# Paired attention value banks, an accumulated weight term in the down projection, and earlier output gains

A Trainium2 kernel in Tile, reviewed for correctness before it was run.

## The reference

~~~python
import jax
import jax.numpy as jnp
from jax import lax
import numpy as np
D_MODEL = 1024
BATCH = 1
SEQ = 1024
DEPTH = 1
EPS = 1e-6
NEG_INF = -1e30
Q_BLOCK = 128
MLA_HEADS = 8
MLA_NOPE = 64
MLA_ROPE = 32
MLA_V = 64
MLA_Q_RANK = 384
MLA_KV_RANK = 256
ROPE_THETA = 10000.0
NSA_HEADS = 8
NSA_KV_HEADS = 2
NSA_REP = NSA_HEADS // NSA_KV_HEADS
NSA_DH = 64
L_CMP = 32
D_CMP = 16
CMP_HID = 128
L_SEL = 64
N_SEL = 16
W_WIN = 512
D_MIX = MLA_HEADS * MLA_V + NSA_HEADS * NSA_DH
NSA_KV = NSA_KV_HEADS * NSA_DH
D_IN = MLA_Q_RANK + MLA_KV_RANK + MLA_ROPE + NSA_HEADS * NSA_DH + 6 * NSA_KV + 3 * NSA_HEADS
D_FF = 2816
CONV_W = 3
kernel_name = 'mla_nsa_hybrid_convffn'
def rmsnorm(x, g):
    x32 = x.astype(jnp.float32)
    y = x32 * lax.rsqrt(jnp.mean(x32 * x32, axis=-1, keepdims=True) + EPS)
    return (y * g.astype(jnp.float32)).astype(x.dtype)
def alibi_slopes(n):
    return jnp.exp2(-8.0 * jnp.arange(1, n + 1, dtype=jnp.float32) / n)
def rope_tables(S, dim):
    inv = 1.0 / (ROPE_THETA ** (jnp.arange(0, dim, 2, dtype=jnp.float32) / dim))
    ang = jnp.arange(S, dtype=jnp.float32)[:, None] * inv[None, :]
    return jnp.cos(ang), jnp.sin(ang)
def apply_rope(x, cos, sin):
    x1, x2 = jnp.split(x, 2, axis=-1)
    c = cos.astype(x.dtype)
    s = sin.astype(x.dtype)
    return jnp.concatenate([x1 * c - x2 * s, x2 * c + x1 * s], axis=-1)
def mla_attention(c_q, c_kv, k_rope, q_norm, kv_norm, w_uq, w_ukv):
    B, S, _ = c_q.shape
    H = MLA_HEADS
    q = (rmsnorm(c_q, q_norm) @ w_uq).reshape(B, S, H, MLA_NOPE + MLA_ROPE)
    kv = (rmsnorm(c_kv, kv_norm) @ w_ukv).reshape(B, S, H, MLA_NOPE + MLA_V)
    q_nope, q_rope = q[..., :MLA_NOPE], q[..., MLA_NOPE:]
    k_nope, v = kv[..., :MLA_NOPE], kv[..., MLA_NOPE:]
    cos, sin = rope_tables(S, MLA_ROPE)
    q_rope = apply_rope(q_rope, cos[:, None, :], sin[:, None, :])
    k_rope = apply_rope(k_rope, cos, sin)
    scale = (MLA_NOPE + MLA_ROPE) ** -0.5
    nq = S // Q_BLOCK
    qn = q_nope.reshape(B, nq, Q_BLOCK, H, MLA_NOPE).transpose(1, 0, 2, 3, 4)
    qr = q_rope.reshape(B, nq, Q_BLOCK, H, MLA_ROPE).transpose(1, 0, 2, 3, 4)
    kpos = jnp.arange(S)
    def block(args):
        qn_b, qr_b, qb = args
        s = (jnp.einsum('bqhd,bkhd->bhqk', qn_b, k_nope)
             + jnp.einsum('bqhd,bkd->bhqk', qr_b, k_rope)).astype(jnp.float32) * scale
        qpos = qb * Q_BLOCK + jnp.arange(Q_BLOCK)
        s = jnp.where(kpos[None, :] <= qpos[:, None], s, NEG_INF)
        p = jax.nn.softmax(s, axis=-1).astype(v.dtype)
        return jnp.einsum('bhqk,bkhd->bqhd', p, v)
    o = lax.map(block, (qn, qr, jnp.arange(nq)))
    return o.transpose(1, 0, 2, 3, 4).reshape(B, S, H * MLA_V)
def nsa_attention(q, k_c, v_c, k_s, v_s, k_w, v_w, gates,
                  pos_k, pos_v, ck_w1, ck_w2, cv_w1, cv_w2):
    B, S, G, R, dh = q.shape
    dt = q.dtype
    slopes = alibi_slopes(NSA_HEADS).reshape(G, R)
    scale = dh ** -0.5
    t = jnp.arange(S)
    n_cmp = (S - L_CMP) // D_CMP + 1
    tok = jnp.arange(n_cmp)[:, None] * D_CMP + jnp.arange(L_CMP)[None, :]
    def compress(a, pos, w1, w2):
        blocks = a[:, tok] + pos[None, None, :, None, :]
        hid = jax.nn.gelu(jnp.einsum('bnlgd,lde->bnge', blocks, w1))
        return jnp.einsum('bnge,ed->bngd', hid, w2)
    kc = compress(k_c, pos_k, ck_w1, ck_w2)
    vc = compress(v_c, pos_v, cv_w1, cv_w2)
    blk_end = jnp.arange(n_cmp) * D_CMP + L_CMP - 1
    dist_c = t[:, None] - blk_end[None, :]
    mask_c = dist_c >= 0
    s_c = (jnp.einsum('bsgrd,bngd->bgrsn', q, kc).astype(jnp.float32) * scale
           - slopes[:, :, None, None] * dist_c.astype(jnp.float32))
    p_cmp = jax.nn.softmax(jnp.where(mask_c, s_c, NEG_INF), axis=-1) * mask_c
    o_cmp = jnp.einsum('bgrsn,bngd->bsgrd', p_cmp.astype(dt), vc)
    n_blk = S // L_SEL
    cs = jnp.arange(n_cmp) * D_CMP
    ss = jnp.arange(n_blk) * L_SEL
    overlap = ((cs[:, None] < ss[None, :] + L_SEL)
               & (cs[:, None] + L_CMP > ss[None, :])).astype(jnp.float32)
    imp = jnp.einsum('bgrsn,nj->bgsj', p_cmp, overlap)
    cur = (t // L_SEL)[:, None]
    j = jnp.arange(n_blk)[None, :]
    imp = jnp.where(j > cur, -jnp.inf, imp)
    imp = jnp.where((j == 0) | (j == cur) | (j == cur - 1), jnp.inf, imp)
    n_top = min(N_SEL, n_blk)
    _, idx = lax.top_k(imp, n_top)
    kb = k_s.reshape(B, n_blk, L_SEL, G, dh).transpose(0, 3, 1, 2, 4)
    vb = v_s.reshape(B, n_blk, L_SEL, G, dh).transpose(0, 3, 1, 2, 4)
    nq = S // Q_BLOCK
    q_ch = q.reshape(B, nq, Q_BLOCK, G, R, dh).transpose(1, 0, 2, 3, 4, 5)
    idx_ch = idx.reshape(B, G, nq, Q_BLOCK, n_top).transpose(2, 0, 1, 3, 4)
    bi = jnp.arange(B)[:, None, None, None]
    gi = jnp.arange(G)[None, :, None, None]
    def sel_block(args):
        q_b, idx_b, qb = args
        kg = kb[bi, gi, idx_b]
        vg = vb[bi, gi, idx_b]
        tq = qb * Q_BLOCK + jnp.arange(Q_BLOCK)
        kpos = idx_b[..., None] * L_SEL + jnp.arange(L_SEL)
        dist = (tq[None, None, :, None, None] - kpos)[:, :, None]
        s = (jnp.einsum('bqgrd,bgqnld->bgrqnl', q_b, kg).astype(jnp.float32) * scale
             - slopes[None, :, :, None, None, None] * dist.astype(jnp.float32))
        s = jnp.where(dist >= 0, s, NEG_INF).reshape(B, G, R, Q_BLOCK, n_top * L_SEL)
        p = jax.nn.softmax(s, axis=-1).reshape(B, G, R, Q_BLOCK, n_top, L_SEL).astype(dt)
        return jnp.einsum('bgrqnl,bgqnld->bqgrd', p, vg)
    o_sel = lax.map(sel_block, (q_ch, idx_ch, jnp.arange(nq)))
    o_sel = o_sel.transpose(1, 0, 2, 3, 4, 5).reshape(B, S, G, R, dh)
    n_prev = W_WIN // Q_BLOCK
    def bands(a):
        ap = jnp.pad(a, ((0, 0), (W_WIN, 0), (0, 0), (0, 0)))
        ap = ap.reshape(B, nq + n_prev, Q_BLOCK, G, dh)
        return jnp.concatenate([ap[:, i:i + nq] for i in range(n_prev + 1)], axis=2)
    kw = bands(k_w)
    vw = bands(v_w)
    qw = q.reshape(B, nq, Q_BLOCK, G, R, dh)
    tq = t.reshape(nq, Q_BLOCK)
    kpos = jnp.arange(nq)[:, None] * Q_BLOCK - W_WIN + jnp.arange((n_prev + 1) * Q_BLOCK)[None, :]
    dist_w = tq[:, :, None] - kpos[:, None, :]
    mask_w = (dist_w >= 0) & (dist_w < W_WIN) & (kpos[:, None, :] >= 0)
    s_w = (jnp.einsum('bnqgrd,bnkgd->bgrnqk', qw, kw).astype(jnp.float32) * scale
           - slopes[:, :, None, None, None] * dist_w.astype(jnp.float32))
    p_w = jax.nn.softmax(jnp.where(mask_w, s_w, NEG_INF), axis=-1).astype(dt)
    o_win = jnp.einsum('bgrnqk,bnkgd->bnqgrd', p_w, vw).reshape(B, S, G, R, dh)
    g = jax.nn.sigmoid(gates.astype(jnp.float32)).astype(dt)
    o = g[..., 0:1] * o_cmp + g[..., 1:2] * o_sel + g[..., 2:3] * o_win
    return o.reshape(B, S, G * R * dh)
def token_mixer(n, w_in, q_norm, kv_norm, w_uq, w_ukv, pos_k, pos_v,
                ck_w1, ck_w2, cv_w1, cv_w2, w_o):
    B, S, _ = n.shape
    z = n @ w_in
    sizes = [MLA_Q_RANK, MLA_KV_RANK, MLA_ROPE, NSA_HEADS * NSA_DH] + [NSA_KV] * 6 + [3 * NSA_HEADS]
    offs = [int(o) for o in np.cumsum(sizes)[:-1]]
    (c_q, c_kv, k_rope, q_n, kc, vc, ks, vs, kwin, vwin, gt) = jnp.split(z, offs, axis=-1)
    o_mla = mla_attention(c_q, c_kv, k_rope, q_norm, kv_norm, w_uq, w_ukv)
    G, R, dh = NSA_KV_HEADS, NSA_REP, NSA_DH
    kvs = (B, S, G, dh)
    o_nsa = nsa_attention(q_n.reshape(B, S, G, R, dh),
                          kc.reshape(kvs), vc.reshape(kvs), ks.reshape(kvs), vs.reshape(kvs),
                          kwin.reshape(kvs), vwin.reshape(kvs), gt.reshape(B, S, G, R, 3),
                          pos_k, pos_v, ck_w1, ck_w2, cv_w1, cv_w2)
    return jnp.concatenate([o_mla, o_nsa], axis=-1) @ w_o
def conv_ffn(x, norm_g, w_up, conv_w, conv_b, w_down):
    S = x.shape[1]
    h = rmsnorm(x, norm_g) @ w_up
    hp = jnp.pad(h, ((0, 0), (CONV_W - 1, 0), (0, 0)))
    hc = conv_b
    for i in range(CONV_W):
        hc = hc + hp[:, i:i + S] * conv_w[i]
    gate, up = jnp.split(hc, 2, axis=-1)
    return (jax.nn.silu(gate) * up) @ w_down
def setup_inputs(seed: int = 0) -> dict:
    key = jax.random.key(seed)
    ks = jax.random.split(key, 20)
    f32 = jnp.float32
    L = DEPTH
    def nrm(k, shape, fan_in):
        return jax.random.normal(k, shape, f32) * (fan_in ** -0.5)
    def gain(k, shape):
        return 1.0 + 0.01 * jax.random.normal(k, shape, f32)
    return {
        'x': jax.random.normal(ks[0], (BATCH, SEQ, D_MODEL), f32),
        'attn_norm': gain(ks[1], (L, D_MODEL)),
        'w_in': nrm(ks[2], (L, D_MODEL, D_IN), D_MODEL),
        'q_norm': gain(ks[3], (L, MLA_Q_RANK)),
        'kv_norm': gain(ks[4], (L, MLA_KV_RANK)),
        'w_uq': nrm(ks[5], (L, MLA_Q_RANK, MLA_HEADS * (MLA_NOPE + MLA_ROPE)), MLA_Q_RANK),
        'w_ukv': nrm(ks[6], (L, MLA_KV_RANK, MLA_HEADS * (MLA_NOPE + MLA_V)), MLA_KV_RANK),
        'cmp_pos_k': 0.1 * jax.random.normal(ks[7], (L, L_CMP, NSA_DH), f32),
        'cmp_pos_v': 0.1 * jax.random.normal(ks[8], (L, L_CMP, NSA_DH), f32),
        'cmp_k_w1': nrm(ks[9], (L, L_CMP, NSA_DH, CMP_HID), L_CMP * NSA_DH),
        'cmp_k_w2': nrm(ks[10], (L, CMP_HID, NSA_DH), CMP_HID),
        'cmp_v_w1': nrm(ks[11], (L, L_CMP, NSA_DH, CMP_HID), L_CMP * NSA_DH),
        'cmp_v_w2': nrm(ks[12], (L, CMP_HID, NSA_DH), CMP_HID),
        'w_o': nrm(ks[13], (L, D_MIX, D_MODEL), D_MIX),
        'ffn_norm': gain(ks[14], (L, D_MODEL)),
        'w_up': nrm(ks[15], (L, D_MODEL, 2 * D_FF), D_MODEL),
        'conv_w': nrm(ks[16], (L, CONV_W, 2 * D_FF), CONV_W),
        'conv_b': 0.01 * jax.random.normal(ks[17], (L, 2 * D_FF), f32),
        'w_down': nrm(ks[18], (L, D_FF, D_MODEL), D_FF),
        'final_norm': gain(ks[19], (D_MODEL,)),
    }
def reference(x, attn_norm, w_in, q_norm, kv_norm, w_uq, w_ukv, cmp_pos_k, cmp_pos_v,
              cmp_k_w1, cmp_k_w2, cmp_v_w1, cmp_v_w2, w_o, ffn_norm, w_up, conv_w,
              conv_b, w_down, final_norm):
    h = x
    for l in range(DEPTH):
        h = h + token_mixer(rmsnorm(h, attn_norm[l]), w_in[l], q_norm[l], kv_norm[l],
                            w_uq[l], w_ukv[l], cmp_pos_k[l], cmp_pos_v[l],
                            cmp_k_w1[l], cmp_k_w2[l], cmp_v_w1[l], cmp_v_w2[l], w_o[l])
        h = h + conv_ffn(h, ffn_norm[l], w_up[l], conv_w[l], conv_b[l], w_down[l])
    return rmsnorm(h, final_norm)
_drawn_inputs = setup_inputs
def setup_inputs(seed=0):
    import zlib
    import numpy as np
    out = dict(_drawn_inputs(seed))
    spreads = {}
    factors = {'attn_norm': 8.0,
     'q_norm': 8.0,
     'kv_norm': 8.0,
     'cmp_pos_k': 8.0,
     'ffn_norm': 32.247,
     'conv_b': 32.195,
     'final_norm': 32.258,
     'cmp_pos_v': 8.0}
    for name, (base, spread) in spreads.items():
        noise = np.random.default_rng([zlib.crc32(name.encode()), seed]).standard_normal(out[name].shape)
        drawn = base * np.exp(spread * noise) if base else spread * noise
        out[name] = jnp.asarray(drawn.astype(out[name].dtype))
    for name, factor in factors.items():
        out[name] = (out[name] * factor).astype(out[name].dtype)
    return out
~~~

## The kernel before

This version passed the check below.

Parts that the change does not touch are left out, as marked.

~~~python
from contextlib import ExitStack
import numpy as np
import concourse.bass as bass
import concourse.tile as tile
from concourse import mybir
from concourse._compat import with_exitstack
F32 = mybir.dt.float32
F32R = mybir.dt.float32r
AF = mybir.ActivationFunctionType
OP = mybir.AluOpType
AX = mybir.AxisListType.X
PSUM = bass.MemoryType.PSUM
DRAM = bass.MemoryType.DRAM
P = 128
T = 1024
DM = 1024
NQ = T // P
KD = DM // P
RANK_Q, RANK_KV = 384, 256
NF = 2816 // P
EPS = 1e-6
BIG = 1e30
TOP = 3e38
NCMP = 63
MLA_SCALE = 96 ** -0.5
SLOPES = [2.0 ** -(h + 1) for h in range(8)]
C_AN, C_QN, C_KVN, C_FN, C_ON = 0, 8, 11, 13, 21
C_CW, C_CB = 29, 29 + 3 * 2 * NF
C_PK = C_CB + 2 * NF
C_PV = C_PK + 32
C_QS = C_PV + 32
C_SL = C_QS + 4
NPRM = C_SL + 8
NS = 37
NW = 3
NT = 4
NH = 10
WARM = 8
RC, RR = (6, 0), (6, 2)
@with_exitstack
def body(ctx: ExitStack, tc: tile.TileContext, io, out):
    nc = tc.nc
    sb = ctx.enter_context(tc.tile_pool(name="sb", bufs=1))
    ps = ctx.enter_context(tc.tile_pool(name="ps", bufs=1, space=PSUM))
    dr = ctx.enter_context(tc.tile_pool(name="dr", bufs=1, space=DRAM))
    uid = [0]
    def nm(s):
        uid[0] += 1
        return f"{s}{uid[0]}"
    def big(shape, dt=F32, name="s"):
        return sb.tile(shape, dt, name=nm(name), tag="s", bufs=NS)
    def half(shape, dt=F32, name="h"):
        return sb.tile(shape, dt, name=nm(name), tag="h", bufs=NH)
    def const(shape, dt=F32, name="c"):
        return sb.tile(shape, dt, name=name, bufs=1)
    def wide(shape, dt=F32, name="wt"):
        return sb.tile(shape, dt, name=nm(name), tag="wt", bufs=NT)
    def small(shape, tag, bufs, dt=F32):
        return sb.tile(shape, dt, name=nm(tag), tag=tag, bufs=bufs)
    def psA():
        return ps.tile([P, 2, 512], F32, name=nm("A"), tag="A", bufs=2)
    def psB():
        return ps.tile([P, 512], F32, name=nm("B"), tag="B", bufs=3)
# ... lines 64 to 72 left out
    def sub(e, o, a, b):
        if e == "dve":
            dve.tensor_tensor(out=o, in0=a, in1=f(b), op=OP.subtract)
        else:
            pool.tensor_tensor(out=o, in0=a, in1=f(b), op=OP.subtract)
    def split(x, he="act", le="pool", new=big):
        hi, lo = new(list(x.shape), F32R, "hi"), new(list(x.shape), F32R, "lo")
        if he == "act":
# ... lines 81 to 84 left out
        return hi, lo
    def split_g(x, g, into=None):
        hi, lo = into or (big(list(x.shape), F32R, "hi"), big(list(x.shape), F32R, "lo"))
        act(hi, x, AF.Copy, scale=g)
# ... lines 89 to 95 left out
    dve.memset(ones, 1.0)
    def col(c, n=1):
        return prm[:, c:c + n]
    def load_w(ap, shape):
        w = sb.tile(shape, F32, name=nm("w"), tag="w", bufs=NW)
# ... lines 101 to 105 left out
    clock, pend = [0], []
    def later(n, fn):
        pend.append((clock[0] + n, fn))
    def tick():
# ... lines 110 to 117 left out
    turn = {}
    def sumsq(acc, x, first, e=None):
        if first:
            act(acc, x, AF.Square)
# ... lines 122 to 125 left out
    def rms_cols(accs, n):
# ... lines 127 to 145 left out
        return cs
    def rms_rows(rs, cs):
        for c in range(0, len(cs), 4):
            w = min(4, len(cs) - c)
# ... lines 150 to 156 left out
    def mm3(outs, wh, wl, hs, ls, start, stop):
# ... lines 158 to 161 left out
        for c in range(n):
            mm(outs[c], wl, hs[c], start=False, stop=stop)
    def evac_scaled(outs, scale, rs, name="z"):
        t = big([P, T], name=name)
        for c in range(2):
# ... lines 167 to 177 left out
    M_KC, M_VC, M_KS, M_KW, M_QN, M_CQ, M_CKV = 0, 1, 2, 3, 4, 8, 11
# ... lines 179 to 193 left out
    def first_weights(m, k0, n, new, new_parts, e, dma):
        t, w = new([P, n, P], name="w0"), new_parts([P, 2, n, P], F32R, "w0p")
        in_turn(dma, t, io["w_in"][m][:, k0:k0 + n])
        def parts():
            act(w[:, 0], t, AF.Copy)
            sub(e, w[:, 1], t, w[:, 0])
# ... lines 200 to 202 left out
    def x_tile(k, s):
        n = s.stop - s.start
        x = big([P, n], name="x")
        in_turn(load, x, io["xT"][k * P:(k + 1) * P, s])
        def parts():
            if n < T and not x0:
                x0.extend(big([P, T], F32R, t) for t in ("hi", "lo"))
# ... lines 210 to 264 left out
    ksw_d = dr.tile([2, P, T], F32, name="kswd")
    qn_d = dr.tile([P, 4, T], F32, name="qnd")
# ... lines 267 to 343 left out
    q_d = dr.tile([8, 2, 96, T], F32, name="qd")
    k_d = dr.tile([8, 2, 64, T], F32, name="kd")
    kr_d = dr.tile([2, 32, T], F32, name="krd")
# ... lines 347 to 381 left out
    def latent(n, m0, count, rank, gain):
        def done(o):
            L = lat[n]
# ... lines 385 to 390 left out
            L.setdefault("parts", []).append(None)
            def parts():
                L["parts"][i] = split_g(t, col(gain + i))
            later(2, parts)
# ... lines 395 to 435 left out
    later(56, masks)
    def proj(n, m, scale):
        w, L = wts[n], lat[n]
        a = psA()
# ... lines 440 to 447 left out
    def mla_value(i):
# ... lines 449 to 451 left out
        for k in range(2):
            wh, wl = wts["kv"][k]
            mm(b, ckv[k][0][:, s], wh[:, 512:1024], start=k == 0, stop=False)
            mm(b, ckv[k][0][:, s], wl[:, 512:1024], start=False, stop=False)
            mm(b, ckv[k][1][:, s], wh[:, 512:1024], start=False, stop=k == 1)
        act(vm[i // 2][:, i % 2], b, AF.Copy, scale=lat["kv"]["rc"][i])
        tick()
    def put_rows(t, dst, m, new=big):
        for j, t in enumerate(split_rows(t, P, new)):
            for a in range(2):
                side(dst[2 * m + a, j, 0:64, :], f(t)[64 * a:64 * a + 64])
    def put_rope(t, m):
        for j, t in enumerate(split_rows(t, P)):
            for a in range(4):
                side(q_d[4 * m + a, j, 64:96, :], f(t)[32 * a:32 * a + 32])
    def query(m):
        t = proj("q", m, -MLA_SCALE)
# ... lines 469 to 477 left out
    def dup(j, g):
        t = sb.tile([P, T], F32, name=nm("kw"), tag="w", bufs=NW)
# ... lines 480 to 482 left out
    used = {"act": 0.0, "dve": 0.0}
    def copy_out(o, b, n):
        ca, cd = 0.06 + n * 0.83e-3, 0.08 + n * 1.04e-3
        if used["act"] + ca <= used["dve"] + cd:
            act(o, b, AF.Copy)
            used["act"] += ca
        else:
            dve.tensor_copy(o, b)
            used["dve"] += cd
    class Unit:
        def __init__(self, rows, value, sink):
            self.rows, self.value, self.sink = rows, value, sink
            self.pt = {}
            self.nb = [r["n"] // P for r in rows]
        def products(self, y):
            r = self.rows[y]
            n = r["n"]
            r["seg"] = seg = 1 if n <= 512 else 2
            w = n // seg
            r["a"] = a = psA()
            passes = r["passes"]()
            for j, (lh, rh) in enumerate(passes):
                for s in range(seg):
                    mm(a[:, s, :w], lh, rh[:, s * w:(s + 1) * w], start=j == 0, stop=j == len(passes) - 1)
        def soften(self, y):
            r = self.rows[y]
# ... lines 509 to 511 left out
            dve.tensor_tensor_reduce(out=p.rearrange("p (a b) -> p a b", a=seg), in0=r["a"][:, :seg, :n // seg],
                                     in1=r["d"].rearrange("p (a b) -> p a b", a=seg), scale=r["scale"], scalar=TOP,
                                     op0=OP.add, op1=OP.min, accum_out=low)
            act(p, p, AF.Exp, bias=low, scale=-1.0, accum_out=r["total"])
            used["dve"] += 0.1 + n * 1.04e-3
            used["act"] += 0.3 + n * 0.83e-3
        def turn(self, y, q):
            x, z = divmod(y, 2)
            n = min(4, self.nb[y] - 4 * q)
            if n <= 0:
                return
            b = psB()
            for k in range(n):
                nc.tensor.transpose(b[:, k * P:(k + 1) * P], self.rows[y]["p"][:, (4 * q + k) * P:(4 * q + k + 1) * P],
                                    ident)
            if (x, q) not in self.pt:
                self.pt[x, q] = big([P, 4, 2, P], name="pt")
            copy_out(self.pt[x, q][:, :n, z, :], b[:, :n * P].rearrange("p (k c) -> p k c", k=n), n * P)
        def values(self, part, parts):
            last = max(self.nb)
            lo, hi = last * part // parts, last * (part + 1) // parts
            if part == 0:
                self.o = ps.tile([P, 512], F32, name=nm("O"), tag="O", bufs=1)
            o = self.o
            for k in range(lo, hi):
                for x in range(2):
                    z = 0 if k < self.nb[2 * x] else 1
                    mm(o[64 * x:64 * x + 64, z * P:2 * P], self.value(x, k), self.pt[x, k // 4][:, k % 4, z:, :],
                       start=k == 0, stop=k == last - 1, skip_group_check=True)
            if part == parts - 1:
                self.sink(o[:, :2 * P])
    LAG, PARTS = 4, 1
    def attend(groups):
        rows, pre, at = [], {}, {}
        for group in groups:
            todo = [[(u, y) for y in range(4)] for u, _ in group]
            rest = [r for t in todo[1:] for r in t]
            k = len(rest) // 4
            order = []
            for y in range(4):
                order += [todo[0][y]] + rest[k * y:k * y + k]
            for u, extra in group:
                first = len(rows) + order.index((u, 0))
                final = len(rows) + order.index((u, 3))
                for d, fn in extra:
                    if d == "end":
                        at.setdefault(final + LAG + PARTS + 1, []).append(fn)
                    else:
                        (pre if d <= 0 else at).setdefault(max(0, first + d), []).append(fn)
            rows += order
        end = len(rows)
        n = 0
        while n < end + LAG + PARTS + 1 or any(k >= n for k in at):
            t = rows[n - LAG] if 0 <= n - LAG < end else None
            for fn in pre.pop(n, []):
                fn()
            if n < end:
                u, y = rows[n]
                u.products(y)
            if t:
                t[0].turn(t[1], 0)
            if n < end:
                u.soften(y)
            if t:
                t[0].turn(t[1], 1)
                if t[1] == 3:
                    for part in range(PARTS):
                        at.setdefault(n + 1 + part, []).insert(
                            0, lambda v=t[0], part=part: v.values(part, PARTS))
            for fn in at.pop(n, []):
                fn()
            n += 1
    spill_n = dr.tile([P, 4, T], F32, name="spill_n")
    neg_slope = col(C_SL, 8)
    plan = []
    def nsa_tile(i):
        q = slice(i * P, (i + 1) * P)
        st = {}
        def fetch():
            st["qn"] = half([P, 4, P], name="qn")
            load(st["qn"], qn_d[:, :, q])
        def prep():
            st["tot"] = small([P, 24], "tot", 3)
            st["raw"] = [half([P, 4, P], name="raw") for _ in range(3)]
            if "qn" not in st:
                st["qn"] = load_w(qn_d[:, :, q], [P, 4, P])
            qn = st["qn"]
            st["qs"] = qs = wide([P, 2, 4, P], F32R, "qs")
            for g in range(2):
                a, b = slice(64 * g, 64 * g + 64), slice(64 - 64 * g, 128 - 64 * g)
                act(qs[a, g], qn[a], AF.Copy)
                dve.tensor_tensor(out=qs[b, g], in0=qn[a], in1=f(qs)[a, g], op=OP.subtract)
        def cmp_scores():
            b = psB()
            for r in range(4):
                mm(b[:, r * P:(r + 1) * P], st["qn"][:, r], kcb, start=True, stop=True)
            st["s"] = s = half([P, 8, 64], name="sc")
            dve.tensor_tensor(out=s, in0=b.rearrange("p (h n) -> p h n", h=8),
                              in1=dist["cmp"][:, i:i + 1, :].to_broadcast([P, 8, 64]), op=OP.add)
            low = small([P, 8], "lowc", 3)
            dve.tensor_reduce(out=low, in_=s, op=OP.min, axis=AX)
            pool.tensor_tensor(out=s, in0=s, in1=low[:, :, None].to_broadcast([P, 8, 64]), op=OP.subtract)
            pool.tensor_tensor(out=s, in0=s, in1=neg_slope[:, :, None].to_broadcast([P, 8, 64]), op=OP.mult)
        def cmp_exp():
            s = st["s"]
# ... lines 617 to 619 left out
        def cmp_turn():
# ... lines 621 to 624 left out
            st["tc"] = t = half([P, 512], name="tc")
            copy_out(t, b, 512)
        def cmp_values():
            b = psB()
            mm(b, vcb, st["tc"], start=True, stop=True)
            copy_out(st["raw"][0].rearrange("p r c -> p (r c)"), b, 512)
        def finish():
            b = psB()
            nc.tensor.transpose(b[:24, :P], st["tot"], ident)
            r = small([24, P], "rn", 2)
            dve.tensor_tensor(out=r, in0=b[:24, :P], in1=e1[0:24, q], op=OP.mult)
            dve.reciprocal(r, r)
            if i == 0:
                dve.memset(r[0:8, 0:31], 0.0)
            scr = dr.tile([24, P], F32, name=nm("scr"))
            side(scr, r)
            for br in range(3):
                rb = half([P, 4, P], name="rb")
                for g in range(2):
                    side(rb[64 * g:64 * g + 64], bass.AP(tensor=scr.tensor, offset=scr.offset + (8 * br + 4 * g) * P,
                                                        ap=[[0, 64], [P, 4], [1, P]]))
                o = st["raw"][br]
                pool.tensor_tensor(out=o, in0=o, in1=rb, op=OP.mult)
                if br:
                    pool.tensor_tensor(out=o, in0=o, in1=st["raw"][br - 1], op=OP.add)
            side(spill_n[:, :, q], st["raw"][2])
        def unit(br, rp):
            j = br - 1
            kb, dn, v0 = (0, "sel", 0) if br == 1 else (max(0, i - 4), "win", 128)
            n = (i + 1 - kb) * P
            rows = []
            for g in range(2):
                for r in (2 * rp, 2 * rp + 1):
                    h = 4 * g + r
                    def passes(g=g, r=r):
                        return [(st["qs"][:, g, r], kd[j, g][p][:, kb * P:]) for p in range(2)]
                    rows.append(dict(passes=passes, n=n, scale=SLOPES[h], h=h))
            def value(g, k):
                k += kb
                return vsw[k // 4][:, k % 4, v0 + 64 * g:v0 + 64 * g + 64]
            def sink(o):
                copy_out(st["raw"][br][:, 2 * rp:2 * rp + 2, :].rearrange("p r c -> p (r c)"), o, 256)
            u = Unit(rows, value, sink)
            def totals():
                for row in rows:
                    c = 8 * br + row["h"]
                    row["total"] = st["tot"][:, c:c + 1]
                    row["d"] = dist[dn][:, dist[dn].shape[1] - n:]
            return u, [(-1, totals)]
        us = [unit(1, 0), unit(1, 1), unit(2, 0), unit(2, 1)]
        us[0][1].insert(0, (-8, prep))
        if i == 2:
            us[0][1].insert(0, (-8, fetch))
        us[0][1].append((1, cmp_scores))
        us[0][1].append((4, cmp_exp))
        us[0][1].append((6, cmp_turn))
        us[0][1].append((8, cmp_values))
        us[3][1].append(("end", finish))
        return us
    for i in range(2, NQ):
        plan += [[u] for u in nsa_tile(i)]
    thin = nsa_tile(0) + nsa_tile(1)
    spill_m = dr.tile([4, P, T], F32, name="spill_m")
    ms = {}
    def mla_mask():
        ms["d"] = big([P, T], name="dmla")
        pool.iota(ms["d"], pattern=[[-1, T]], base=T - P, channel_multiplier=1, allow_small_or_imprecise_dtypes=True)
        pool.tensor_scalar(ms["d"], ms["d"], 0.0, BIG, op0=OP.is_lt, op1=OP.mult)
    ot = [[None, None] for _ in range(KD)]
    final = {}
    def put_ot(k, c, x):
        ot[k][c] = t = big([P, 2, 512], F32R, "ot")
        act(t[:, 0], x, AF.Copy)
        sub("dve", t[:, 1], x, t[:, 0])
    def fetch_ot(k):
# ... lines 700 to 702 left out
    def mla_pair(p):
        st = {}
        def prep():
            st["tot"] = small([P, 2, 2, 4], "totm", 2)
            st["raw"] = big([P, T], name="rawm")
            st["k"] = []
            for a in range(2):
# ... lines 710 to 714 left out
        def unit(u):
# ... lines 716 to 726 left out
                    row["total"] = st["tot"][:, i // 4, y // 2, i % 4:i % 4 + 1]
                    row["d"] = ms["d"][:, T - row["n"]:]
            for a in range(2):
                for z in range(2):
                    def passes(a=a, z=z):
                        qh, ql = ut["q"][0:96, a, 0, z], ut["q"][0:96, a, 1, z]
                        kh, kl = st["k"][a]
                        return [(qh, kh[0:96]), (qh, kl[0:96]), (ql, kh[0:96])]
                    rows.append(dict(passes=passes, n=(2 * u + z + 1) * P, scale=1.0))
            def value(a, k):
                c = (2 * p + a) * 64
                return vm[k // 2][:, k % 2, c:c + 64]
            def sink(o):
                copy_out(st["raw"][:, 2 * u * P:(2 * u + 2) * P], o, 256)
            return Unit(rows, value, sink), [(-6, queries), (-1, totals)]
        def finish(c):
            b = psB()
            t = slice(c * 512, (c + 1) * 512)
            nc.tensor.transpose(b[:8, :P], st["tot"][:, c].rearrange("p a i -> p (a i)"), ident)
            r = small([8, P], "rn", 2)
            dve.reciprocal(r, b[:8, :P])
            raw = st["raw"][:, t]
            if p == 3:
                b = psB()
                for j in range(4):
                    mm(b[:, j * P:(j + 1) * P], sel[:, j], r, start=True, stop=True)
                dve.tensor_tensor(out=raw, in0=raw, in1=b, op=OP.mult)
            else:
                scr = dr.tile([8, P], F32, name=nm("scm"))
                side(scr, r)
                rb = half([P, 512], name="rbm")
                for a in range(2):
                    side(rb[64 * a:64 * a + 64], bass.AP(tensor=scr.tensor, offset=scr.offset + a * 512,
                                                        ap=[[0, 64], [1, 512]]))
                pool.tensor_tensor(out=raw, in0=raw, in1=rb, op=OP.mult)
            if p < 2:
                side(spill_m[p, :, t], raw)
                return
            final[p, c] = lambda: put_ot(p, c, raw)
        us = [unit(u) for u in (3, 2, 1, 0)]
        us[0][1].insert(0, (-9, prep))
        if p == 0:
            us[0][1].insert(0, (-9, mla_mask))
        us[1][1].append(("end", lambda: finish(1)))
        us[3][1].append(("end", lambda: finish(0)))
        if p == 2:
            for j, k in enumerate((4, 5)):
                us[3][1].append((2 * j + 1, lambda k=k: fetch_ot(k)))
        if p == 3:
            for j, k in enumerate((6, 7, 0, 1)):
                us[j // 2][1].append((2 * (j % 2) + 1, lambda k=k: fetch_ot(k)))
            us[2][1].append((1, lambda: final[2, 1]()))
            us[2][1].append((3, lambda: final[2, 0]()))
            us[3][1].append(("end", lambda: final[3, 1]()))
            us[3][1].append(("end", lambda: final[3, 0]()))
        return us
    for j, u in enumerate(mla_pair(0)):
        plan.append([u] + thin[2 * j:2 * j + 2])
# ... lines 785 to 789 left out
    ckvs = latent("kv", M_CKV, 2, RANK_KV, C_KVN)
    values = Values()
    def queries(*ms):
        return [lambda m=m: query(m) for m in ms]
    def start_kv():
        for j, fn in enumerate(weights("kv", io["w_ukv"], 2, 1024)):
            later(1 + 3 * j, fn)
    def keys_and_values():
        vm.extend(big([P, 2, 512], name="v") for _ in range(4))
        for m in range(4):
# ... lines 800 to 802 left out
            if m == 1:
                values.prep()
                mask_sel()
        for n, fn in enumerate([lambda j=j, g=g: dup(j, g) for j in range(2) for g in range(2)]):
            later(2 + 3 * n, fn)
        later(1, fetch_first)
        later(10, prep_first)
        values.run()
    for j, fn in enumerate(weights("q", io["w_uq"], 3, 768)):
        later(26 + 5 * j, fn)
    items = [Dense(io["w_in"][M_KW], done_kw), Dense(io["w_gr"], done_gr, 64)] + cqs + [qs[0]]
# ... lines 814 to 818 left out
    x2_d = dr.tile([KD, P, T], F32, name="x2d")
    order = [4, 5, 6, 7, 0, 1, 2, 3]
    def cut(c):
        return slice(c * 512, (c + 1) * 512)
    def acc3(b, wh, wl, h, l, start, stop, skip=False):
        mm(b, wh, h, start=start, stop=False, skip_group_check=skip)
        mm(b, wh, l, start=False, stop=False, skip_group_check=skip)
        mm(b, wl, h, start=False, stop=stop, skip_group_check=skip)
    class Half:
# ... lines 828 to 846 left out
        def rows(self):
            self.rs = half([P, 512], name="rs2")
            rms_rows(self.rs, self.rc)
        def norm(self, m, split_it=True):
            x = self.x[m]
            dve.scalar_tensor_tensor(x, x, col(C_FN + m), self.rs, op0=OP.mult, op1=OP.mult)
# ... lines 853 to 875 left out
    CROWDED = 5
    hid_d = [dr.tile([P, T], F32, name=nm("hidd")) for _ in range(NF)]
# ... lines 878 to 905 left out
    class Weights:
        def __init__(self, m):
            self.m, self.sums = m, {}
        def fetch(self, tag="w", bufs=NW):
            g, u = [sb.tile([P, KD, P], F32, name=nm("w"), tag=tag, bufs=bufs) for _ in range(2)]
# ... lines 911 to 913 left out
        def get(self, n):
# ... lines 915 to 923 left out
            return t
        def parts(self, j, new):
            x = self.get(("a11", "s2", "a12", "s3", "s1", "a22", "s4")[j])
            t = new([P, 2, 4, P], F32R, "wp")
# ... lines 928 to 935 left out
    class Pair:
# ... lines 937 to 955 left out
        def run(self, j):
# ... lines 957 to 978 left out
            elif j == 2:
                act(hg[:, :512], o, AF.Copy)
            elif j == 3:
                self.u3 = add(half([P, 512], name="u3"), self.p1)
# ... lines 983 to 987 left out
            elif j == 5:
                add(hu[:, :512], self.q[:, 1] if self.early else self.p1)
                if self.early:
                    gated(self.m, hg, hu, True)
            else:
                add(hg[:, 512:], self.u2)
                gated(self.m, hg, hu, False)
    EARLY = 3
    pairs = [Pair(m) for m in range(NF)]
    steps = [(p, j) for p in pairs for j in range(7) if p.m >= EARLY or j not in (6, 3)]
    AHEAD = 6
    F0, F1 = 1, 4
# ... lines 1000 to 1002 left out
    KF = NF // 2
    LOADS, PARTS_AHEAD, HELD, SKEW = 4, 2, 3, 2
    def side_by_side(y, x):
        r = [(y, k) for k in range(SKEW)]
        for k in range(KF):
            r += [(x, k)] + ([(y, k + SKEW)] if k + SKEW < KF else [])
        return r
    down = [("2", k) for k in range(KF)] + side_by_side("6", "5") + side_by_side("1", "7")
    down += [("4", k) for k in range(KF)] + [("3", k) for k in range(KF)]
    live, ops, acc, res = {}, {}, {}, {}
    def fetch_down(i):
        if i >= len(down):
            return
        name, k = down[i]
        top, bottom = [io["w_down"][(j * KF + k) * P:(j * KF + k + 1) * P] for j in range(2)]
        def get(n, ap):
            live[n, k] = t = half([P, 512], name=n)
            load(t, ap)
        if name in "23":
            get("a12", bottom[:, :512])
        if name in "24":
            get("b21", hid_d[KF + k][:, :512])
        if name in "64":
            get("a22", bottom[:, 512:])
        if name in "61":
            live["row", k] = load_w(top, [P, DM])
        if name == "6":
            live["b1", k] = big([P, T], name="b1")
            load(live["b1", k], hid_d[k])
            if k % 2 == 0:
                t = big([P, 2, 512], name="b22")
                live["b22", k], live["b22", k + 1] = t[:, 0], t[:, 1]
            load(live["b22", k], hid_d[KF + k][:, 512:])
    def prep_down(i):
        if i >= len(down):
            return
        name, k = down[i]
        def tt(e, o, a, op, b):
            e.tensor_tensor(out=o, in0=a, in1=b, op=op)
        add, minus = OP.add, OP.subtract
        g = {n: live[n, k] for n in ("row", "a12", "a22", "b1", "b21", "b22", "st", "s2", "s3") if (n, k) in live}
        if "row" in g:
            a11, a21 = halves(g["row"])
        if "b1" in g:
            b11, b12 = halves(g["b1"])
        if name == "2":
            a, b = g["a12"], g["b21"]
        elif name == "6":
            live["st", k] = st = big([P, 2, 512], name="st")
            if k % 2 == 0:
                t = big([P, 2, 512], name="s2")
                live["s2", k], live["s2", k + 1] = t[:, 0], t[:, 1]
            a, b = live["s2", k], half([P, 512], name="t2")
            tt(dve, st[:, 0], a21, add, g["a22"])
            tt(dve, st[:, 1], b12, minus, b11)
            tt(dve, a, st[:, 0], minus, a11)
            tt(dve, b, g["b22"], minus, st[:, 1])
        elif name == "5":
            a, b = g["st"][:, 0], g["st"][:, 1]
        elif name == "1":
            live["s3", k] = half([P, 512], name="s3")
            tt(dve, live["s3", k], a11, minus, a21)
            a, b = a11, b11
        elif name == "7":
            tt(dve, b12, g["b22"], minus, b12)
            a, b = g["s3"], b12
        elif name == "4":
            a, b = g["a22"], g["b21"]
            tt(dve, b, b, minus, b11)
        else:
            a, b = g["s2"], g["b22"]
            tt(dve, a, g["a12"], minus, a)
        ops[name, k] = wide([P, 2, 512], F32R, "wp"), big([P, 2, 512], F32R, "bp")
        for x, t in ((a, ops[name, k][0]), (b, ops[name, k][1])):
            act(t[:, 0], x, AF.Copy)
            sub("dve", t[:, 1], x, t[:, 0])
        if name == "7":
            tt(dve, g["b1"][:, 0:512], b11, add, b12)
    def banks(name):
        if name in "614":
            return [psB() for _ in range(3)] + [ps.tile([P, 512], F32, name=nm("O"), tag="O", bufs=1)]
        a = [psA(), psA()]
        return [a[m // 2][:, m % 2] for m in range(4)]
    def block_tiles(name):
        res[name] = [big([P, 2, 512], name=name) for _ in range(2)]
    def at(name, m):
        return res[name][m // 2][:, m % 2]
    def x2_into(t, m, c):
        load(t, x2_d[m:m + 2, :, cut(c)].rearrange("k p t -> p k t"))
    def sum_into(e, o, a, b):
        e.tensor_tensor(out=o, in0=a, in1=b, op=OP.add)
    def plus_x2(name, j, m, c):
        side(res[name][j], x2_d[m:m + 2, :, cut(c)].rearrange("k p t -> p k t"), accum_op=OP.add)
    class Out:
        def __init__(self):
            self.sq = half([P, 512], name="sq3")
            self.first = True
        def add(self, x):
            if self.first:
                act(self.sq, x, AF.Square)
            else:
                t = half([P, 512], name="sq")
                act(t, x, AF.Square)
                sum_into(dve, self.sq, t, self.sq)
            self.first = False
    outs = {}
    def before(name):
        if name == "2":
            block_tiles("c11")
            for j in range(2):
                x2_into(res["c11"][j], 2 * j, 0)
        elif name == "4":
            block_tiles("c21")
            for j in range(2):
                x2_into(res["c21"][j], 4 + 2 * j, 0)
    def after(name):
        b = acc.pop(name)
        if name == "2":
            for m in range(4):
                sum_into(dve, at("c11", m), b[m], at("c11", m))
        elif name in "65":
            block_tiles("p" + name)
            for m in range(4):
                act(at("p" + name, m), b[m], AF.Copy)
        elif name == "1":
            block_tiles("p1")
            for m in range(4):
                act(at("p1", m), b[m], AF.Copy)
                sum_into(dve, at("p6", m), b[m], at("p6", m))
            block_tiles("c12")
            for j in range(2):
                sum_into(dve, res["c12"][j], res["p6"][j], res["p5"][j])
                later(2 + 4 * j, lambda j=j: sum_into(dve, res["c11"][j], res["c11"][j], res["p1"][j]))
        elif name == "7":
            for m in range(4):
                sum_into(dve, at("p6", m), b[m], at("p6", m))
            for j in range(2):
                later(2 + 4 * j, lambda j=j: sum_into(dve, res["c21"][j], res["c21"][j], res["p6"][j]))
                later(4 + 4 * j, lambda j=j: sum_into(dve, res["p5"][j], res["p5"][j], res["p6"][j]))
                later(16 + 4 * j, lambda j=j: plus_x2("p5", j, 4 + 2 * j, 1))
                later(48 + 4 * j, lambda j=j: plus_x2("c12", j, 2 * j, 1))
            outs[0] = Out()
            for m in range(4):
                later(30 + 2 * m, lambda m=m: outs[0].add(at("c11", m)))
        elif name == "4":
            for m in range(4):
                sum_into(dve, at("c21", m), b[m], at("c21", m))
            for m in range(4):
                later(2 + 2 * m, lambda m=m: outs[0].add(at("c21", m)))
            later(14, lambda: res.update(rc=rms_cols([outs[0].sq], DM)))
            def rows():
                res["rs"] = big([P, 512], name="rs3")
                rms_rows(res["rs"], res["rc"])
            later(20, rows)
            for m in range(KD):
                later(20 + 2 * m, lambda m=m: finish("c11" if m < 4 else "c21", m % 4, m, slice(0, 512), res["rs"], 0))
            outs[1] = Out()
            for m in range(4):
                later(12 + 2 * m, lambda m=m: outs[1].add(at("p5", m)))
            for m in (2, 3):
                later(20 + m, lambda m=m: act(at("p5", m), at("p5", m), AF.Copy, scale=col(C_ON + 4 + m)))
    def finish(name, j, m, s, rs, c):
        x = at(name, j)[:, s]
        dve.scalar_tensor_tensor(x, x, col(C_ON + m), rs, op0=OP.mult, op1=OP.mult)
        if m % 2:
            put_out(m - 1, c, s, res[name][j // 2][:, :, s])
    def put_out(m, c, s, y):
        move(out[m * P:(m + 2) * P, cut(c)][:, s].rearrange("(k p) t -> p k t", k=2), y)
    def tail():
        held = [ops.pop(("3", k)) for k in range(KF - HELD, KF)]
        b = acc.pop("3")
        rc, rs = {}, {}
        def cols(t):
            rc[t] = rms_cols([outs[1].sq[:, t * 256:(t + 1) * 256], sq[t]], DM)
        sq = {}
        for t in range(2):
            s = slice(t * 256, (t + 1) * 256)
            for m in (0, 2, 1, 3):
                w = slice(m * P, (m + 1) * P)
                for i, (a, x) in enumerate(held):
                    acc3(b[m][:, s], a[:, 0, w], a[:, 1, w], x[:, 0, s], x[:, 1, s], False, i == HELD - 1, True)
                y = at("c12", m)[:, s]
                sum_into(dve, y, b[m][:, s], y)
                q = half([P, 256], name="sq")
                act(q, y, AF.Square)
                if m < 3:
                    sum_into(dve, outs[1].sq[:, s], q, outs[1].sq[:, s])
                sq[t] = q
                if t == 1 and m == 2:
                    cols(0)
        rs[0] = rms_rows(None, rc[0])
        cols(1)
        for t in range(2):
            s = slice(t * 256, (t + 1) * 256)
            if t:
                rs[1] = rms_rows(None, rc[1])
            r = half([P, 256], name="rst")
            act(r, rs[t], AF.Copy)
            y = res["p5"][1][:, :, s]
            pool.tensor_tensor(out=y, in0=y, in1=r[:, None, :].to_broadcast([P, 2, 256]), op=OP.mult)
            for m in range(KD - 2):
                finish("c12" if m < 4 else "p5", m % 4, m, s, rs[t], 1)
            put_out(KD - 2, 1, s, y)
    h1.fetch(0)
    wo_prep(0)
    wo_prep(1)
    wo_prep(2, big)
    wo_tiles(h1, [0, 1])
    for m in range(2, KD):
        wo_prep(m + 1)
        wo_tiles(h1, [m])
    later(6, h1.cols)
    later(12, h1.rows)
    for m in range(KD):
        later(14 + m, lambda m=m: h1.norm(m, m >= 4))
    for j in range(2):
        later(24 + 2 * j, lambda j=j: combine("t3", j))
    h0.fetch(0)
    for m in range(KD):
        if m < KD - 1:
            wo_prep(KD + m + 1)
        if 0 <= m - F0 < EARLY:
            pairs[m - F0].fetch_early()
# ... lines 1226 to 1231 left out
    later(8, h0.rows)
    for m in range(KD):
        later(9 + m, lambda m=m: h0.norm(m))
    for i, n in enumerate(("t2", "t1", "t4")):
# ... lines 1236 to 1264 left out
def layout(inputs):
# ... lines 1266 to 1322 left out
    d["rope"] = np.stack([np.tile(np.concatenate([c, c]), (4, 1)), np.tile(np.concatenate([-s, s]), (4, 1))], 1)
    return {k: np.ascontiguousarray(v, f4) for k, v in d.items()}
def kernel(**inputs):
# ... lines 1326 to 1329 left out
    io = {n: nc.dram_tensor(f"in_{n}", a.shape, F32, kind="ExternalInput").ap() for n, a in arrays.items()}
    out = nc.dram_tensor("out_t", (DM, T), F32, kind="ExternalOutput").ap()
# ... lines 1332 to 1336 left out
~~~

## The change

Two neighbouring attention units now share one full PSUM bank for their value products, so a single 512-column copy evacuates both halves. In the Strassen-style down projection the weight term is kept negated, so that `a12` is added by an accumulating DMA instead of a load and a vector subtract; the sixth product is negated back on evacuation. The final norm's gains for the last 512 tokens are applied early on ScalarE, which leaves one broadcast multiply per pair of row blocks at the end.

~~~diff
--- before.py
+++ after.py
@@ -492,8 +492,10 @@
     class Unit:
         def __init__(self, rows, value, sink):
             self.rows, self.value, self.sink = rows, value, sink
             self.pt = {}
+            self.mate = None
+            self.left = True
             self.nb = [r["n"] // P for r in rows]
         def products(self, y):
             r = self.rows[y]
             n = r["n"]
@@ -526,22 +528,31 @@
                                     ident)
             if (x, q) not in self.pt:
                 self.pt[x, q] = big([P, 4, 2, P], name="pt")
             copy_out(self.pt[x, q][:, :n, z, :], b[:, :n * P].rearrange("p (k c) -> p k c", k=n), n * P)
-        def values(self, part, parts):
+        def values(self, o):
             last = max(self.nb)
-            lo, hi = last * part // parts, last * (part + 1) // parts
-            if part == 0:
-                self.o = ps.tile([P, 512], F32, name=nm("O"), tag="O", bufs=1)
-            o = self.o
-            for k in range(lo, hi):
+            for k in range(last):
                 for x in range(2):
                     z = 0 if k < self.nb[2 * x] else 1
                     mm(o[64 * x:64 * x + 64, z * P:2 * P], self.value(x, k), self.pt[x, k // 4][:, k % 4, z:, :],
                        start=k == 0, stop=k == last - 1, skip_group_check=True)
-            if part == parts - 1:
-                self.sink(o[:, :2 * P])
-    LAG, PARTS = 4, 1
+        def finish_rows(self):
+            if self.mate is not None and not self.mate.turned:
+                self.turned = True
+                return
+            o = ps.tile([P, 512], F32, name=nm("O"), tag="O", bufs=1)
+            if self.mate is None:
+                self.values(o[:, :256])
+                self.sink(o[:, :256])
+                return
+            for u in (self.mate, self):
+                u.values(o[:, 0:256] if u.left else o[:, 256:512])
+            self.sink(o, True)
+        turned = False
+    def together(a, b, a_left):
+        a.mate, b.mate, a.left, b.left = b, a, a_left, not a_left
+    LAG = 4
     def attend(groups):
         rows, pre, at = [], {}, {}
         for group in groups:
             todo = [[(u, y) for y in range(4)] for u, _ in group]
@@ -554,15 +565,15 @@
                 first = len(rows) + order.index((u, 0))
                 final = len(rows) + order.index((u, 3))
                 for d, fn in extra:
                     if d == "end":
-                        at.setdefault(final + LAG + PARTS + 1, []).append(fn)
+                        at.setdefault(final + LAG + 2, []).append(fn)
                     else:
                         (pre if d <= 0 else at).setdefault(max(0, first + d), []).append(fn)
             rows += order
         end = len(rows)
         n = 0
-        while n < end + LAG + PARTS + 1 or any(k >= n for k in at):
+        while n < end + LAG + 2 or any(k >= n for k in at):
             t = rows[n - LAG] if 0 <= n - LAG < end else None
             for fn in pre.pop(n, []):
                 fn()
             if n < end:
@@ -574,11 +585,9 @@
                 u.soften(y)
             if t:
                 t[0].turn(t[1], 1)
                 if t[1] == 3:
-                    for part in range(PARTS):
-                        at.setdefault(n + 1 + part, []).insert(
-                            0, lambda v=t[0], part=part: v.values(part, PARTS))
+                    at.setdefault(n + 1, []).insert(0, t[0].finish_rows)
             for fn in at.pop(n, []):
                 fn()
             n += 1
     spill_n = dr.tile([P, 4, T], F32, name="spill_n")
@@ -661,18 +670,22 @@
                     rows.append(dict(passes=passes, n=n, scale=SLOPES[h], h=h))
             def value(g, k):
                 k += kb
                 return vsw[k // 4][:, k % 4, v0 + 64 * g:v0 + 64 * g + 64]
-            def sink(o):
-                copy_out(st["raw"][br][:, 2 * rp:2 * rp + 2, :].rearrange("p r c -> p (r c)"), o, 256)
+            def sink(o, both=False):
+                r0, n = (0, 4) if both else (2 * rp, 2)
+                copy_out(st["raw"][br][:, r0:r0 + n, :].rearrange("p r c -> p (r c)"), o, n * P)
             u = Unit(rows, value, sink)
             def totals():
                 for row in rows:
                     c = 8 * br + row["h"]
                     row["total"] = st["tot"][:, c:c + 1]
                     row["d"] = dist[dn][:, dist[dn].shape[1] - n:]
             return u, [(-1, totals)]
         us = [unit(1, 0), unit(1, 1), unit(2, 0), unit(2, 1)]
+        if i > 1:
+            for k in (0, 2):
+                together(us[k][0], us[k + 1][0], True)
         us[0][1].insert(0, (-8, prep))
         if i == 2:
             us[0][1].insert(0, (-8, fetch))
         us[0][1].append((1, cmp_scores))
@@ -735,10 +748,11 @@
                     rows.append(dict(passes=passes, n=(2 * u + z + 1) * P, scale=1.0))
             def value(a, k):
                 c = (2 * p + a) * 64
                 return vm[k // 2][:, k % 2, c:c + 64]
-            def sink(o):
-                copy_out(st["raw"][:, 2 * u * P:(2 * u + 2) * P], o, 256)
+            def sink(o, both=False):
+                n = 4 if both else 2
+                copy_out(st["raw"][:, 2 * u * P:(2 * u + n) * P], o, n * P)
             return Unit(rows, value, sink), [(-6, queries), (-1, totals)]
         def finish(c):
             b = psB()
             t = slice(c * 512, (c + 1) * 512)
@@ -763,8 +777,11 @@
                 side(spill_m[p, :, t], raw)
                 return
             final[p, c] = lambda: put_ot(p, c, raw)
         us = [unit(u) for u in (3, 2, 1, 0)]
+        if p:
+            for k in (0, 2):
+                together(us[k][0], us[k + 1][0], False)
         us[0][1].insert(0, (-9, prep))
         if p == 0:
             us[0][1].insert(0, (-9, mla_mask))
         us[1][1].append(("end", lambda: finish(1)))
@@ -1017,10 +1034,14 @@
         top, bottom = [io["w_down"][(j * KF + k) * P:(j * KF + k + 1) * P] for j in range(2)]
         def get(n, ap):
             live[n, k] = t = half([P, 512], name=n)
             load(t, ap)
-        if name in "23":
+        if name == "2":
             get("a12", bottom[:, :512])
+        if name == "4" and k % 2 == 0:
+            n = min(2, KF - k)
+            side(live["s2pair", k][:, :n], io["w_down"][(KF + k) * P:(KF + k + n) * P, :512]
+                 .rearrange("(k p) m -> p k m", k=n), accum_op=OP.add)
         if name in "24":
             get("b21", hid_d[KF + k][:, :512])
         if name in "64":
             get("a22", bottom[:, 512:])
@@ -1049,14 +1070,14 @@
             a, b = g["a12"], g["b21"]
         elif name == "6":
             live["st", k] = st = big([P, 2, 512], name="st")
             if k % 2 == 0:
-                t = big([P, 2, 512], name="s2")
+                live["s2pair", k] = t = big([P, 2, 512], name="s2")
                 live["s2", k], live["s2", k + 1] = t[:, 0], t[:, 1]
             a, b = live["s2", k], half([P, 512], name="t2")
             tt(dve, st[:, 0], a21, add, g["a22"])
             tt(dve, st[:, 1], b12, minus, b11)
-            tt(dve, a, st[:, 0], minus, a11)
+            tt(dve, a, a11, minus, st[:, 0])
             tt(dve, b, g["b22"], minus, st[:, 1])
         elif name == "5":
             a, b = g["st"][:, 0], g["st"][:, 1]
         elif name == "1":
@@ -1070,9 +1091,8 @@
             a, b = g["a22"], g["b21"]
             tt(dve, b, b, minus, b11)
         else:
             a, b = g["s2"], g["b22"]
-            tt(dve, a, g["a12"], minus, a)
         ops[name, k] = wide([P, 2, 512], F32R, "wp"), big([P, 2, 512], F32R, "bp")
         for x, t in ((a, ops[name, k][0]), (b, ops[name, k][1])):
             act(t[:, 0], x, AF.Copy)
             sub("dve", t[:, 1], x, t[:, 0])
@@ -1122,9 +1142,9 @@
                 sum_into(dve, at("c11", m), b[m], at("c11", m))
         elif name in "65":
             block_tiles("p" + name)
             for m in range(4):
-                act(at("p" + name, m), b[m], AF.Copy)
+                act(at("p" + name, m), b[m], AF.Copy, scale=-1.0 if name == "6" else 1.0)
         elif name == "1":
             block_tiles("p1")
             for m in range(4):
                 act(at("p1", m), b[m], AF.Copy)
@@ -1158,10 +1178,13 @@
                 later(20 + 2 * m, lambda m=m: finish("c11" if m < 4 else "c21", m % 4, m, slice(0, 512), res["rs"], 0))
             outs[1] = Out()
             for m in range(4):
                 later(12 + 2 * m, lambda m=m: outs[1].add(at("p5", m)))
-            for m in (2, 3):
-                later(20 + m, lambda m=m: act(at("p5", m), at("p5", m), AF.Copy, scale=col(C_ON + 4 + m)))
+            for m in range(4):
+                later(20 + m, lambda m=m: gain("p5", m, 4 + m, slice(0, 512)))
+    def gain(name, j, m, s):
+        x = at(name, j)[:, s]
+        act(x, x, AF.Copy, scale=col(C_ON + m))
     def finish(name, j, m, s, rs, c):
         x = at(name, j)[:, s]
         dve.scalar_tensor_tensor(x, x, col(C_ON + m), rs, op0=OP.mult, op1=OP.mult)
         if m % 2:
@@ -1187,8 +1210,9 @@
                 act(q, y, AF.Square)
                 if m < 3:
                     sum_into(dve, outs[1].sq[:, s], q, outs[1].sq[:, s])
                 sq[t] = q
+                gain("c12", m, m, s)
                 if t == 1 and m == 2:
                     cols(0)
         rs[0] = rms_rows(None, rc[0])
         cols(1)
@@ -1197,13 +1221,13 @@
             if t:
                 rs[1] = rms_rows(None, rc[1])
             r = half([P, 256], name="rst")
             act(r, rs[t], AF.Copy)
-            y = res["p5"][1][:, :, s]
-            pool.tensor_tensor(out=y, in0=y, in1=r[:, None, :].to_broadcast([P, 2, 256]), op=OP.mult)
-            for m in range(KD - 2):
-                finish("c12" if m < 4 else "p5", m % 4, m, s, rs[t], 1)
-            put_out(KD - 2, 1, s, y)
+            for e, by, name, j in ((pool, r, "p5", 1), (dve, rs[t], "c12", 0), (dve, rs[t], "c12", 1),
+                                   (dve, rs[t], "p5", 0)):
+                y = res[name][j][:, :, s]
+                e.tensor_tensor(out=y, in0=y, in1=by[:, None, :].to_broadcast([P, 2, 256]), op=OP.mult)
+                put_out(2 * j + (4 if name == "p5" else 0), 1, s, y)
     h1.fetch(0)
     wo_prep(0)
     wo_prep(1)
     wo_prep(2, big)
~~~

## The check

The check is the build for the chip, then a run in the instruction-level simulator with its race detector on. The run must end, and the outputs must be finite and agree with the reference within bounds. The ways it can end:

A. it passes
B. a data race: two accesses to the same memory (SBUF, PSUM or DRAM) that nothing orders, a PSUM bank conflict among them
C. a semaphore race: a wait that different increments can meet, or an increment or clear that is not ordered with a wait and can change what the wait sees
D. deadlock or hang: instructions wait on each other for ever, whether the build finds the cycle, the simulator stops, or the run times out
E. NaN or inf turns up in an output or on the way
F. wrong values: finite, but they differ from the reference by more than the check allows
G. a read of memory that was never written or still holds another tile's data, or an access out of bounds
H. the build refuses the kernel: no space, an operand or instruction that the hardware rules do not allow, or a check of the builder such as low-precision accumulation
I. the chip stops the program with an error

## The review, before the run

**`s` slots (NS = 37), least trusted.** The first unit of a pair now keeps its `pt` tiles until its mate has been turned. The build can end in a deadlock if live tiles in code order exceed 37, so the peaks are worked out here. Some allocations are not shown and are inferred from use.

- Tile i = 7, four rows into the window units. The earlier pair holds 4 + 4 `pt` and the new unit adds 2, since `nb` = 5 needs q = 0 and 1.
  - The transposes read `p` before `copy_out` first writes `pt`. `pt` plus `p` therefore peaks at 14 (9 + 5, then 10 + 4).
  - Residents are `kd` 8, `vsw` 2, `vm` 4 and the two large masks at most 2. The compressed mask and `e1` add at most 2 if they live there.
  - `mla_mask` and `prep` at -9 add 1 + 4. The total is 35 to 37. The MLA query tile would add one if it were not `wide`; NT = 4 matches two `qs` plus two query tiles.
- MLA pair 3, four rows into `us[2]`: `ot` 14, `vm` 4, keys 4, mask 1, `pt` 9, and at most 5 `p`. The total is at most 37.
- Pair 0 and the thin tiles are not mated (`if p:`, `if i > 1:`), so the group with the longest holds is unchanged.

It fits, with little slack.

**The shared O bank.** `finish_rows` runs the mate's whole accumulation, then its own. The second `start=k == 0` clears written-bits over the bank, but the Trainium skill's PSUM page says data stays. The first group is already complete, so nothing accumulates onto cleared bits. `cmp_scores` already issues four `start=True` matmuls into one bank and reads them all. One `sink(o, True)` follows every matmul, and Tile orders same-bank accesses.

**Placement.** NSA: the left unit has rp = 0 and fills columns 0:256, which are r = 0, 1. The sink writes `r0, n = (0, 4)`, so either unit's sink is right. MLA: `together(..., False)` puts u = 3 or 1 on the right. The sink that runs belongs to the later unit, u = 2 or 0, giving 512:1024 or 0:512. The visible one-unit NSA groups and the order of `us` put the larger u first.

**Timing in `attend`.** `finish_rows` goes at final + LAG + 1 and "end" work at final + LAG + 2. That equals the old `LAG + PARTS + 1`, so `finish` still sees complete `raw` tiles. The loop bound covers the last entry.

**Down projection.** `s2` is now a11 − st. Product 6 is negated and `scale=-1.0` restores it before `p6` is summed. Product 3 needs a12 − (st − a11), which is a12 + the new `s2`.
- The accumulate is issued at ("4", k) for even k, after every "6" has read `s2` and before any "3" prep. Tile sees it as a write and orders it.
- Rows `(KF + k) * P` match `bottom`. With KF = 11, k = 10 gives n = 1, so the unwritten second half is not touched.
- `plus_x2` already uses `side` with `accum_op`, so the queue is legal. Stale `a12` entries in `g` are not read.

**Output gains.** `outs[1].add` on `p5` falls due at 12 to 18 and `gain` at 20 to 23, so squares use ungained values. For `c12`, `gain` follows the Square and touches only slice `s`. Column indices are 4 + m for `p5` and m for `c12`. The four `put_out` calls start at blocks 6, 0, 2 and 4, which covers all eight.

**Engine rules.** Pool reads the SBUF copy `r`. DVE reads `rs[t]`, presumably PSUM, as its only PSUM input. The broadcast form is already used on slices such as `neg_slope`.

**Numerics and space.** Negation is exact and the gain only reorders multiplications. No tag or size grows, so SBUF allocation is unchanged.

Chances: A 79%, B 2%, C 1%, D 11%, E 1%, F 3%, G 1%, H 2%, I 0%.

Forecast: A

## The result

The version passed the check. It also gave the right result on a Trainium2 chip.

## Which parts matter

Each of these was run through the same check:

- the change without its part at lines 767 to 1053 (from `us[0][1].insert(0, (-9, prep))`) of the kernel before: gave wrong values ("output 0 (1, 1024, 1024): relative error 3.721e-01 (under 2e-2 is asked for); farthest at (0, 801, 444): -5.734699249267578 for 98.27810668945312")

## Why

**The weight term of product 3.** Three edits have to agree.
- Product 6 now stores its operand negated: `tt(dve, a, a11, minus, st[:, 0])`, which is a11 − (a21 + a22).
- The evacuation restores the sign with `scale=-1.0 if name == "6" else 1.0`, so `p6` enters the later sums as before.
- Product 3 needs a12 + a11 − a21 − a22. The dropped `tt(dve, a, g["a12"], minus, a)` is replaced by the DMA with `accum_op=OP.add` into `live["s2pair", k]`.

In code order the DMA is issued when ("4", k) is fetched. `down` places every "6" and "1" step before "4" and every "3" step after it. The "6" prep writes and reads `s2` first, the DMA adds to it, and the "3" prep reads it last. Tile orders these accesses to the same tile.

The run with lines 767 to 1053 left out decides this place. That part holds the accumulating DMA, its `s2pair` name, the narrowed `a12` load and the MLA pairing; without it `a12` is loaded again for product 3 but nothing reads it. The negated `s2` and the dropped subtract stayed, so product 3 used an operand without a12. The result was a relative error of 3.721e-01.

The farthest element, token 801 and feature 444, lies in the second half of the tokens and in feature block 3. That is the `c12` block, the one place where `tail` adds product 3.

The even-k step covers all 11 row blocks: five DMAs with n = 2 and, at k = 10, one with `min(2, KF - k)` = 1. A fixed n of 2 at k = 10 would have touched the half that was never written and indexed past the rows of `w_down` (not run).

**The shared O bank.** `finish_rows` returns for the first unit and allocates `o` only for the second. It then runs one unit's whole accumulation, then the other's. The second group's `start=k == 0` clears written-bits over the bank. The Trainium skill, "PSUM — Partial Sum Buffer", says that bits are cleared and data is not, so the finished half survives. Interleaving the two units over k would have made the first overwrite its partial sums (not run).

**Which half, and who writes it out.** The sink that runs is the later unit's. For NSA it uses `(0, 4) if both`, which suits either unit. For MLA it starts at `2 * u * P`, so the later unit must be the smaller u. The order `(3, 2, 1, 0)` and `together(us[k][0], us[k + 1][0], False)` place u = 3 or 1 on the right and u = 2 or 0 on the left. If the larger u had finished last, its slice would have started too far along and run past `raw` for u = 3 (not run).

**Timing.** The paired evacuation is at final + LAG + 1 and the "end" functions at final + LAG + 2, so `finish` follows complete `raw` tiles.

**Gains.** In `tail`, `gain("c12", m, m, s)` follows the Square. For `p5` the squares are due at 12 to 18 and the gains at 20 to 23. A gain placed before its Square would have changed the norm (not run).

**Not settled.** The first unit of a pair holds its `pt` tiles longer. The build shows that this finds slots, but not how many of the 37 `s` slots remain free. No run isolates the pairing or the gains. In the run above the MLA pairing was removed together with the DMA; the code's unpaired path is the earlier one, so the wrong values are ascribed to the missing a12.

## On a chip

The accumulating DMA into `s2` must have no other access to the same bytes beside it: the Trainium skill, "DMA: Bandwidth & Descriptors", says the accumulate reads its destination and writes it later, with nothing holding the bytes between. This version is also reported to have given the right result on a Trainium2 chip; nothing shown says how many times it was run or how fast.

## The review in hindsight

The forecast was right. The step that decided the numeric side was "Product 3 needs a12 − (st − a11), which is a12 + the new `s2`", together with placing the accumulate after every "6" and before any "3". The run with that DMA left out agrees: the values go wrong, and the farthest one is in the block that product 3 feeds. The argument for the shared bank, that the first group is already complete when the second clears the bits, follows from the loop in `finish_rows`.

One flaw is real. The slot section ends with "It fits, with little slack", but its totals of 35 to 37 rest on residents that the review itself says are inferred. The passing build confirms that it fits, but neither the slack nor the count, so the 11% on a deadlock was a fair price for what could not be counted.

## What to carry to other kernels

When a subtraction is replaced by an accumulating DMA, write out the sign of the stored operand at every use and check that each reader of the old value comes before the DMA in code order and each reader of the new value after it, and that waits order them on the chip (here Tile adds them). The run with the DMA left out shows that the sign edits and the dropped subtract without it give finite but wrong values. When two accumulation groups share a PSUM bank and a quadrant, and each begins with a start, check that one is finished before the other starts: a start clears written-bits over the whole bank in the quadrants it writes and keeps the data.
